# A change to a kernel

A Trainium2 kernel in Tile. Each change is traced through the code before it is run; then its result is given, and at the end why.

## The inputs

From the reference program:

~~~python
D_MODEL = 2048
BATCH = 1
SEQ = 256
DEPTH = 1
CHUNK = 64
Q_BLOCK = 128
D_PLE = 256
EPS = 1e-6
POOL_WIDTH = D_MODEL // 2
POOL_WINDOWS = (2, 4, 8, 16)
POOL_GROUPS = len(POOL_WINDOWS)
POOL_GROUP_WIDTH = POOL_WIDTH // POOL_GROUPS
V_HEAD = 128
MLA_HEADS = (D_MODEL // 2) // V_HEAD
MLA_WIDTH = MLA_HEADS * V_HEAD
QK_NOPE = 128
QK_ROPE = 64
QK_HEAD = QK_NOPE + QK_ROPE
Q_LORA = 512
KV_LORA = 512
ROPE_THETA = 10000.0
MIX_WIDTH = POOL_WIDTH + MLA_WIDTH
IN_COLS = POOL_WIDTH + Q_LORA + KV_LORA + QK_ROPE
PEER_HEADS = 8
PEER_NKEYS = 128
PEER_EXPERTS = PEER_NKEYS * PEER_NKEYS
PEER_DKEY = 256
PEER_HALF = PEER_DKEY // 2
PEER_TOPK = 16
PEER_TOK_BLOCK = 128
kernel_name = "hybrid_pool_mla_peer_ple"
_drawn_inputs = setup_inputs
def setup_inputs(seed: int = 0) -> dict:
    key = jax.random.key(seed)
    ks = jax.random.split(key, 24)
    f32 = jnp.float32
    def nrm(k, shape, scale):
        return jax.random.normal(k, shape, f32) * scale
    def gain(k, n):
        return 1.0 + 0.02 * jax.random.normal(k, (DEPTH, n), f32)
    x = jax.random.normal(ks[0], (BATCH, SEQ, D_MODEL), f32)
    p = jax.random.normal(ks[1], (DEPTH, BATCH, SEQ, D_PLE), f32)
    offs = jax.random.randint(ks[2], (BATCH, 1), 0, 4096, dtype=jnp.int32)
    positions = offs + jnp.arange(SEQ, dtype=jnp.int32)[None, :]
    return {
        "x": x,
        "p": p,
        "positions": positions,
        "mix_norm_gain": gain(ks[3], D_MODEL),
        "w_in": nrm(ks[4], (DEPTH, D_MODEL, IN_COLS), D_MODEL ** -0.5),
        "w_pool": nrm(ks[5], (DEPTH, POOL_GROUPS, POOL_GROUP_WIDTH, POOL_GROUP_WIDTH), POOL_GROUP_WIDTH ** -0.5),
        "pool_scale": 1.0 + 0.1 * jax.random.normal(ks[6], (DEPTH, POOL_WIDTH), f32),
        "q_lat_gain": gain(ks[7], Q_LORA),
        "kv_lat_gain": gain(ks[8], KV_LORA),
        "w_uq": nrm(ks[9], (DEPTH, Q_LORA, MLA_HEADS * QK_HEAD), Q_LORA ** -0.5),
        "w_ukv": nrm(ks[10], (DEPTH, KV_LORA, MLA_HEADS * (QK_NOPE + V_HEAD)), KV_LORA ** -0.5),
        "q_norm_gain": gain(ks[11], QK_HEAD),
        "k_norm_gain": gain(ks[12], QK_HEAD),
        "w_out": nrm(ks[13], (DEPTH, MIX_WIDTH, D_MODEL), MIX_WIDTH ** -0.5),
        "ffn_norm_gain": gain(ks[14], D_MODEL),
        "w_pq": nrm(ks[15], (DEPTH, D_MODEL, PEER_HEADS * PEER_DKEY), D_MODEL ** -0.5),
        "sub_k1": nrm(ks[16], (DEPTH, PEER_HEADS, PEER_NKEYS, PEER_HALF), PEER_HALF ** -0.5),
        "sub_k2": nrm(ks[17], (DEPTH, PEER_HEADS, PEER_NKEYS, PEER_HALF), PEER_HALF ** -0.5),
        "expert_u": nrm(ks[18], (DEPTH, PEER_EXPERTS, D_MODEL), D_MODEL ** -0.5),
        "expert_v": nrm(ks[19], (DEPTH, PEER_EXPERTS, D_MODEL), PEER_HEADS ** -0.5),
        "ple_norm_gain": gain(ks[20], D_MODEL),
        "w_ple_gate": nrm(ks[21], (DEPTH, D_MODEL, D_MODEL), D_MODEL ** -0.5),
        "w_ple_proj": nrm(ks[22], (DEPTH, D_PLE, D_MODEL), D_PLE ** -0.5),
    }
def setup_inputs(seed=0):
    import zlib
    import numpy as np
    out = dict(_drawn_inputs(seed))
    spreads = {}
    factors = {'mix_norm_gain': 3.13,
     'q_lat_gain': 8.0,
     'kv_lat_gain': 6.905,
     'q_norm_gain': 8.0,
     'k_norm_gain': 7.628,
     'ffn_norm_gain': 14.696,
     'ple_norm_gain': 64.0}
    for name, (base, spread) in spreads.items():
        noise = np.random.default_rng([zlib.crc32(name.encode()), seed]).standard_normal(out[name].shape)
        drawn = base * np.exp(spread * noise) if base else spread * noise
        out[name] = __import__('jax').numpy.asarray(drawn.astype(out[name].dtype))
    for name, factor in factors.items():
        out[name] = (out[name] * factor).astype(out[name].dtype)
    return out
~~~

## The kernel

This version passes the check below. Parts that the changes do not touch are left out, as marked.

~~~python
from collections import deque
import numpy as np
import concourse.bass as bass
import concourse.tile as tile
from concourse import mybir
F32 = mybir.dt.float32
F32R = mybir.dt.float32r
BF16 = mybir.dt.bfloat16
I32 = mybir.dt.int32
U32 = mybir.dt.uint32
AF = mybir.ActivationFunctionType
OP = mybir.AluOpType
AX = mybir.AxisListType
PSUM = bass.MemoryType.PSUM
DRAM = bass.MemoryType.DRAM
P = 128
T = 256
D = 2048
KT = D // P
EPS = 1e-6
NH = 8
NE = 128
TOPK = 16
NEG = -3.0e38
MASK = -1.0e30
CAPS = (32, 10, 22, 10, 23)
CLASSES = len(CAPS)
TILE0 = tuple(sum(CAPS[:c]) for c in range(CLASSES))
BLOCKS = ((0, 1), (0,), (0,), (1,), (1,))
# ... lines 30 to 41 stand in the diff
ROPE_THETA = 10000.0
class Feed:
    def __init__(self, nc, pool, units, loads=2, splits=2, on_pool=()):
        self.nc, self.pool, self.units = nc, pool, units
        self.loads, self.splits, self.on_pool = loads, splits, on_pool
        self.raw = {}
        self.parts = [(u, i) for u, (_, cols, parts, _) in enumerate(units) for i in range(parts)]
        self.ready = deque()
        self.n_load = self.n_split = self.n_got = 0
        self.end = len(units)
        self.scale = {}
    def load(self, upto):
        while self.n_load < min(upto + 1, self.end):
            src, cols, parts, by_part = self.units[self.n_load]
            if callable(src):
                self.raw[self.n_load] = src()
# ... lines 58 to 61 left out
            if by_part:
                for i in range(parts):
                    self.nc.scalar.dma_start(raw[:, i * w:(i + 1) * w], src[:, i * w:(i + 1) * w])
            else:
                self.nc.sync.dma_start(raw[:, :cols], src)
            self.raw[self.n_load] = raw
            self.n_load += 1
    def split(self, upto):
        while self.n_split < min(upto + 1, len(self.parts)):
            u, i = self.parts[self.n_split]
            if u >= self.end:
                break
            self.load(u)
            _, cols, parts, _ = self.units[u]
            w = cols // parts
            r = self.raw[u][:, i * w:(i + 1) * w]
            hi = self.pool.tile([P, 1024], F32R, name="hi", tag="hi")
            lo = self.pool.tile([P, 1024], F32R, name="lo", tag="lo")
            scale = self.scale[u]() if u in self.scale else None
            if scale is None:
                self.nc.scalar.copy(hi[:, :w], r)
                eng = self.nc.gpsimd if self.n_split in self.on_pool else self.nc.vector
                eng.tensor_tensor(lo[:, :w], r, hi[:, :w].bitcast(F32), op=OP.subtract)
            else:
                self.nc.scalar.activation(hi[:, :w], r, AF.Copy, scale=scale)
                self.nc.vector.scalar_tensor_tensor(lo[:, :w], r, scale, hi[:, :w].bitcast(F32),
                                                    op0=OP.mult, op1=OP.subtract)
            self.ready.append((hi[:, :w], lo[:, :w], w))
            self.n_split += 1
    def get(self):
        u, _ = self.parts[self.n_got]
        self.load(u + self.loads)
        self.split(self.n_got + self.splits)
        self.n_got += 1
        return self.ready.popleft()
def emit(tc, a):
# ... lines 98 to 101 left out
    def open_pool(**kw):
        cm = tc.tile_pool(bufs=1, **kw)
        return cm, cm.__enter__()
    def close(*cms):
        for cm in cms:
            cm.__exit__(None, None, None)
    const_cm, const = open_pool(name="const")
    strm_cm = tc.tile_pool(name="stream", bufs=3)
    strm = strm_cm.__enter__()
    ps_cm = tc.tile_pool(name="ps", bufs=8, space=PSUM)
    psp = ps_cm.__enter__()
# ... lines 113 to 117 left out
        return psp.tile([P, 512], F32, name="bank", tag="bank")
    units = []
    def unit(src, cols=2048, parts=2, by_part=False):
        units.append((src, cols, parts, by_part))
# ... lines 122 to 125 left out
            unit(a["w_in_kv"][c, g], 1152)
    for c in range(3):
        unit(a["w_uq"][c])
    for c in range(4):
        unit(a["w_ukv"][c])
    for c in range(2):
        for g in range(4):
            unit(a["w_in_p"][c, g])
    unit(a["w_pool"])
    for half in range(2):
        for n in range(4):
            for g in (2 * half, 2 * half + 1):
                unit(a["w_out"][n, g])
    for j in range(16):
        unit(a["w_pq"][j])
# ... lines 141 to 152 stand in the diff
        if START <= j < START + BETWEEN:
            of_scale[len(units)] = lambda n=j - START: vst["scale"](n)
            unit(lambda t=order[j - START]: vst["load"](*t))
    for n in range(4):
# ... lines 157 to 168 stand in the diff
            unit(a["w_gate"][n, g])
    feed = Feed(nc, strm, units)
    feed.end = held
    feed_v = Feed(nc, strm, [(lambda c=c, i=i: vst["load"](c, i), D, 2, False) for c, i in order[BETWEEN:]], loads=3,
                  on_pool=ON_POOL)
    feed.scale = of_scale
    feed_v.scale = {u: (lambda n=u + BETWEEN: vst["scale"](n)) for u in range(len(feed_v.units))}
    side = deque()
    def hook(n=1):
        for _ in range(n):
            if side:
                side.popleft()()
    def flush():
        while side:
            side.popleft()()
    def mm3(ps, ah, al, bh, bl, start, stop):
        pe.matmul(ps, ah, bh, start=start, stop=False)
        pe.matmul(ps, ah, bl, start=False, stop=False)
        pe.matmul(ps, al, bh, start=False, stop=stop)
    def split_scaled(hi, lo, src, scale):
        act.activation(hi, src, AF.Copy, scale=scale)
        dve.scalar_tensor_tensor(lo, src, scale, f32(hi), op0=OP.mult, op1=OP.subtract)
    def split(hi, lo, src):
        act.copy(hi, src)
        dve.tensor_tensor(lo, src, f32(hi), op=OP.subtract)
    def evac_scaled(dst, ps, scale):
        act.activation(dst, ps, AF.Copy, scale=scale)
    def tok_mm(kts, n, lhs, psl, after=None, t_major=False):
        lh, ll = lhs
        kts = list(kts)
        i = 0
        part = 0
        while i < len(kts):
            wh, wl, w = feed.get()
# ... lines 203 to 205 left out
            order = [(j, t) for j in range(k) for t in range(2)]
            if t_major:
                order = [(j, t) for t in range(2) for j in range(k)]
            for j, t in order:
# ... lines 210 to 214 left out
            (after or hook)(*((part,) if after else ()))
            part += 1
    def feat_mm(bh, bl, ps, after):
        for i in range(2):
            wh, wl, _ = feed.get()
# ... lines 220 to 230 left out
    h = [fr.tile([P, D], F32, name=f"h{t}") for t in range(2)]
    f1_cm, f1 = open_pool(name="front1")
    gx = f1.tile([P, 64 + T], F32, name="gx", tag="qkr", bufs=2)
    sp.dma_start(gx, a["gains_x0"])
    warm = f1.tile([P, 512], F32, name="warm", tag="junk", bufs=2)[:, 0:8]
# ... lines 236 to 241 left out
    def load_x(g):
        xr = f1.tile([P, 4, T], F32, name="xr", tag="xr", bufs=2)
# ... lines 244 to 249 left out
    def split_x(g, xr):
        for i in range(4):
            kt = 4 * g + i
            src = gx[:, 64:] if kt == 0 else xr[:, i, :]
            split_scaled(xH[:, kt, :], xL[:, kt, :], src, g_mix[:, kt:kt + 1])
# ... lines 255 to 264 left out
    def rsqrt_mean(dst, ss, n, tmp_pool):
        w = dst.shape[-1]
        v = tmp_pool.tile([P, 8], F32, name="rs_v", tag="rs_v", bufs=4)
        dve.tensor_scalar(v[:, :w], ss, 1.0 / n, EPS, op0=OP.mult, op1=OP.add)
        pool.tensor_tensor(dst, v[:, :w], nhalf[:, :w], op=OP.pow)
    zp = [f1.tile([P, 1024], F32, name=f"zp{t}", tag="zp", bufs=2) for t in range(2)]
# ... lines 271 to 274 left out
    def junk(n, dt=F32):
        return f1.tile([P, 512], F32, name="junk", tag="junk", bufs=2)[:, :n]
# ... lines 277 to 288 left out
    tok_mm(range(KT), 512, (xH, xL), psl, after=after_q)
# ... lines 290 to 301 left out
    zrow = f1.tile([P, 512], F32, name="zrow", tag="junk", bufs=2)[0:1, :T]
# ... lines 303 to 311 left out
    zl = [f1.tile([P, 1024], F32, name=f"zl{t}", tag="xr", bufs=2) for t in range(2)]
# ... lines 313 to 315 left out
    def x_norm():
        for t in range(2):
            dve.tensor_reduce(ss1[:, t:t + 1], ssx[:, t, :], axis=AX.X, op=OP.add)
        rsqrt_mean(rstd1, ss1, D, f1)
# ... lines 320 to 339 left out
    def tables(t):
# ... lines 341 to 355 left out
        sincos.append(sc)
    side.append(lambda: lat_stats(0))
    for cb in range(4):
        side.append(lambda cb=cb: lat_T(cb))
    side.append(lambda: tables(0))
    side.append(lambda: tables(1))
    for t in range(2):
        for q in (0, 2):
            side.append(lambda t=t, q=q: (x_stats(t, q), x_stats(t, q + 1)))
    side.append(x_norm)
# ... lines 366 to 379 left out
    for cb in range(4, 8):
        side.append(lambda cb=cb: lat_T(cb))
    lat_norm(0)
    side.append(lambda: (lat_stats(1), kr_stats()))
    side.append(lambda: lat_norm(1))
# ... lines 385 to 392 left out
    qrT = f1.tile([P, 4, T], F32, name="qrT", tag="xr", bufs=2)
    krT = f1.tile([P, 4, T], F32, name="krT", tag="xr", bufs=2)
# ... lines 395 to 398 left out
    qkr = [f1.tile([P, 2, NH, 64], F32, name=f"qkr{t}", tag="qkr", bufs=2) for t in range(2)]
    qr = [x[:, 0] for x in qkr]
    kr = [x[:, 1] for x in qkr]
    def rotary(dst, src, t, nh):
# ... lines 403 to 408 left out
        lo, hi = slice(0, 32), slice(32, 64)
        dve.tensor_tensor(t1[:, :, lo], src[:, :, lo], cb, op=OP.mult)
        dve.tensor_tensor(t1[:, :, hi], src[:, :, hi], cb, op=OP.mult)
        dve.tensor_tensor(t2[:, :, lo], src[:, :, hi], sb, op=OP.mult)
        dve.tensor_tensor(t2[:, :, hi], src[:, :, lo], sb, op=OP.mult)
        dve.tensor_tensor(dst[:, :, lo], t1[:, :, lo], t2[:, :, lo], op=OP.subtract)
        dve.tensor_tensor(dst[:, :, hi], t1[:, :, hi], t2[:, :, hi], op=OP.add)
# ... lines 416 to 433 left out
    def k_rot(t):
        kr1 = f1.tile([P, 1, 64], F32, name="krope", tag="krope", bufs=2)
# ... lines 436 to 439 left out
    for t in range(2):
        side.extend([lambda t=t: q_stats(t, 0), lambda t=t: q_stats(t, 1), lambda t=t: q_norm(t),
# ... lines 442 to 448 left out
    def head_T(j, nope, which):
        dst, gcol, src, rsrc, rdst = ((qT, 0, q3s, qr, qrT), (kT, 1, kvs, kr, krT))[which]
        pt = bank()
        if nope:
            for i in range(2):
                for t in range(2):
                    pe.transpose(pt[:, i * T + t * P:i * T + (t + 1) * P], src[t][:, 2 * j + i, 0:128], ident)
# ... lines 456 to 462 left out
    for t in range(2):
        side.extend([lambda t=t: k_stats(t, 0), lambda t=t: k_stats(t, 1), lambda t=t: k_norm(t),
                     lambda t=t: k_rot(t)])
    for j in range(4):
        for which in range(2):
            side.append(lambda j=j, which=which: (head_T(j, True, which), head_T(j, False, which)))
# ... lines 469 to 475 left out
    def softmax(s, out, mx, sm):
        dve.tensor_reduce(mx, s, axis=AX.X, op=OP.max)
# ... lines 478 to 482 left out
    def scores(j):
        sb = []
        for i in range(2):
# ... lines 486 to 496 left out
            sb.append((o0, o1))
        pp = f1.tile([P, 768], F32, name="pp", tag="qkr", bufs=2)
        for i in range(2):
            mx = f1.tile([P, 2], F32, name="mx", tag="mx", bufs=4)
            sm = f1.tile([P, 2], F32, name="sm", tag="sm", bufs=4)
            softmax(sb[i][0], pp[:, 384 * i:384 * i + P], mx[:, 0:1], sm[:, 0:1])
            softmax(sb[i][1], pp[:, 384 * i + P:384 * (i + 1)], mx[:, 1:2], sm[:, 1:2])
        probs[j] = pp
    pTs = {}
    def probs_T(j):
        pp = probs.pop(j)
        for i in range(2):
            pt = bank()
            for b in range(3):
                pe.transpose(pt[:, b * P:(b + 1) * P], pp[:, 384 * i + b * P:384 * i + (b + 1) * P], ident)
# ... lines 512 to 514 left out
    def heads_out(j):
# ... lines 516 to 523 left out
        split(yH[:, 8 + 2 * j:10 + 2 * j, :].rearrange("p a b -> p (a b)"),
# ... lines 525 to 528 left out
    for c in range(8):
# ... lines 530 to 533 left out
        split(dH[:, c, :], dL[:, c, :], pt[:, :T])
# ... lines 535 to 537 left out
    for i in range(2):
        wh, wl, _ = feed.get()
# ... lines 540 to 551 left out
    def w_out_half(half, n, after=None):
# ... lines 553 to 557 left out
    for j in range(4):
        def after_heads(part, j=j):
            if part == 1:
                probs_T(j)
            elif part == 3:
# ... lines 563 to 569 left out
    gt_cm, gt = open_pool(name="gt", side="right")
# ... lines 571 to 577 left out
    over = gt.tile([P, 4], F32, name="over")
# ... lines 579 to 583 left out
    sel_cm, sel = open_pool(name="sel", side="right")
# ... lines 585 to 592 left out
    hd = dramp.tile([2, P, D], F32, name="hd")
# ... lines 594 to 611 left out
    for n in range(4):
        w_out_half(1, n)
        if n < 3:
            side.extend([lambda n=n: h_T(n, 0), lambda n=n: h_T(n, 1), lambda n=n: h_stats(n)])
    flush()
    def h_end(step):
# ... lines 618 to 620 left out
        else:
            h_stats(3)
            for t in range(2):
                dve.tensor_reduce(ss2[:, t:t + 1], ssh[:, t, :], axis=AX.X, op=OP.add)
                sp.dma_start(hd[t], h[t])
            rsqrt_mean(rstd2, ss2, D, f2)
    ones = f2.tile([P, P], F32, name="ones")
    pool.memset(ones, 1.0)
    def make_R():
        pt = bank()
        for t in range(2):
            dg = f2.tile([P, P], F32, name="dg", tag="dg", bufs=2)
# ... lines 633 to 635 left out
    def make_xn(kt):
        dve.tensor_tensor(hg[:, kt, :], hg[:, kt, :], R, op=OP.mult)
        split(xnH[:, kt, :], xnL[:, kt, :], hg[:, kt, :])
# ... lines 639 to 646 left out
    def top16(vals, idx, src, n):
        rest = sel.tile([P, 256], F32, name="rest", tag="rest", bufs=2)
        dve.max(vals[:, 0:8], src)
        dve.match_replace(rest[:, :n], vals[:, 0:8], src, NEG)
        dve.max(vals[:, 8:16], rest[:, :n])
        dve.max_index(idx[:, 0:8], vals[:, 0:8], src)
        dve.max_index(idx[:, 8:16], vals[:, 8:16], rest[:, :n])
    def select_keys(t, hh, half):
        top16(v12[t][:, half, hh, :], i12[t][:, half, hh, :], ssb[t][:, hh, half, :], P)
    def select_pairs(t, hh):
        cand = sel.tile([P, TOPK, TOPK], F32, name="cand", tag="cand", bufs=2)
# ... lines 658 to 666 left out
    def lookup(t, half, h0):
        hs = slice(h0, h0 + 4)
        eq = sel.tile([P, 4 * TOPK, TOPK], F32, name="eq", tag="eq", bufs=1)
# ... lines 670 to 674 left out
        dve.tensor_reduce(e12[t][:, half, hs, :].rearrange("p h k -> p (h k)"), eq, axis=AX.X, op=OP.add)
    gate = {}
    def gates(t):
        g = sel.tile([P, NH, TOPK], F32, name="g", tag="g", bufs=2)
        sm = sel.tile([P, NH], F32, name="gsm", tag="gsm", bufs=2)
        dve.tensor_tensor(g, vs[t], vs[t][:, :, 0:1].to_broadcast([P, NH, TOPK]), op=OP.subtract)
        act.activation(g, g, AF.Exp)
        dve.tensor_reduce(sm, g, axis=AX.X, op=OP.add)
# ... lines 683 to 685 left out
    def slots_T(t):
# ... lines 687 to 692 left out
        rest = sel.tile([P, P], F32, name="grest", tag="grest")
        part = sel.tile([P, P], BF16, name="gpart", tag="gpart")
        dve.tensor_copy(rest, pt[:, 2 * P:3 * P])
        for i in range(3):
            dve.tensor_copy(part, rest)
            if i < 2:
                dve.tensor_copy(gT[:, i, ts, :], part[:, :, None].to_broadcast([P, P, 2]))
                dve.tensor_tensor(rest, rest, part, op=OP.subtract)
# ... lines 701 to 704 left out
    def key_scores(j):
# ... lines 706 to 711 left out
        if j % 4 == 3:
# ... lines 713 to 716 left out
            for hh in (h0, h0 + 1):
                for t in range(2):
                    side.extend([lambda t=t, hh=hh: select_keys(t, hh, 0), lambda t=t, hh=hh: select_keys(t, hh, 1),
                                 lambda t=t, hh=hh: select_pairs(t, hh)])
    for j in range(16):
        ps = bank()
        def after_pq(part, j=j):
            if j == 0:
                h_end(0)
            else:
                key_scores(j - 1)
                hook()
        feat_mm(hgH, hgL, ps, after_pq)
        qp = f2.tile([P, T], F32, name="qp", tag="qp", bufs=2)
# ... lines 731 to 734 left out
        elif j == 1:
# ... lines 736 to 740 left out
    st = {"tiles": 0, "groups": 0, "wk": None, "CB": None, "n_used": 0, "n_list": 0, "oh": deque(),
          "pace": 0.0, "vp": None, "asked": 0, "due": deque()}
    cms = {}
    onehots = {}
    def open_wk():
        close(sel_cm)
        cms["wk"], st["wk"] = open_pool(name="wk", side="right")
        cms["B"], pB = open_pool(name="actB", side="right")
# ... lines 749 to 751 left out
    def group_hots(g):
        wk = st["wk"]
        onehots[g] = []
        sh = [P, 2, 64, 2]
        for u in range(2):
            tk = 4 * g + 2 * u
            oo = wk.tile([P, 4, 2, P], BF16, name="oo", tag="oo", bufs=3)
            m1 = wk.tile([P, 2, P], BF16, name="m1", tag="m1")
# ... lines 760 to 765 left out
            for i in range(2):
                evac_scaled(oo[:, 2, i], m1[:, i], gT2[:, tk + i:tk + i + 1])
                onehots[g].append((oo[:, 3, i], [oo[:, k, i] for k in range(3)]))
    def group(g):
# ... lines 770 to 776 left out
            m = min(max(st["tiles"] - base, 0), 64)
# ... lines 778 to 781 left out
        st["groups"] += 1
    def u_done(j, ps):
        C = CA if j < 64 else st["CB"]
        dst = C[:, j % 64, :]
        c = 4 * st["groups"]
        if c < T:
            act.activation(dst[:, c:], ps[:, c:T], AF.Gelu_apprx_tanh)
        if c > 0:
            tmp = st["wk"].tile([P, T], F32, name="gl", tag="gl")
            act.activation(tmp[:, :c], ps[:, :c], AF.Gelu_apprx_tanh)
            dve.tensor_tensor(dst[:, :c], tmp[:, :c], dst[:, :c], op=OP.mult)
        st["tiles"] += 1
    coef_rows = (coefD[1:1 + P * N0, :].rearrange("(p i) t -> p i t", i=N0),
                 coefD[1 + P * N0:, :].rearrange("(p i) t -> p i t", i=NE - N0))
    spans = deque([(8 * i, 8 * i + 8) for i in range(15)] + [(120, 124), (124, 126), (126, 127), (127, 128)])
    def write_coefs(eng):
        lo, hi = spans.popleft()
        C, b = (CA, 0) if lo < 64 else (st["CB"], 64)
        rows, r = (coef_rows[0], 0) if lo < N0 else (coef_rows[1], N0)
        eng.dma_start(rows[:, lo - r:hi - r, :], C[:, lo - b:hi - b, :])
    def kept(n, name):
        return st["wk"].tile([P, n], F32, name=name, tag="oo", bufs=3)
    def ring(shape, dt, name):
        return st["vp"].tile(shape, dt, name=name, tag="lt", bufs=3)
    def used(lo, hi, b):
        if "used" not in st:
            ut = kept(512, "used")
            st["used"] = ut[:, 0:2 * P].rearrange("p (b i) -> p b i", b=2)
            st["k1"] = ut[:, 2 * P:3 * P].bitcast(BF16).rearrange("p (k c) -> p k c", c=2)
            pool.iota(st["k1"], pattern=[[1, P], [0, 2]], base=1, channel_multiplier=0,
                      allow_small_or_imprecise_dtypes=True)
        C, o = (CA, 0) if lo < 64 else (st["CB"], 64)
        nz = gT.rearrange("p a t c -> p (a t c)")[:, :(hi - lo) * P].rearrange("p (i t) -> p i t", t=P)
        tc.keep_in_program_order(dve.tensor_single_scalar(
            nz, C[:, lo - o:hi - o, b * P:(b + 1) * P], 0.0, op=OP.not_equal))
        tc.keep_in_program_order(dve.tensor_reduce(st["used"][:, b, lo:hi], nz, axis=AX.X, op=OP.add))
        st["n_used"] = hi
    def open_vp():
# ... lines 820 to 826 stand in the diff
        st["cb"] = ct[:, 0:CLASSES * P].rearrange("p (c i) -> p c i", c=CLASSES)
        st["tot"] = e1T.rearrange("p (c i) k -> p c (i k)", c=4)
        st["tot4"] = e2T.rearrange("p (c i) k -> p c (i k)", c=4)[:, 0]
        st["ones"], st["tri"] = ct[:, 6 * P:6 * P + 1], ct[:, 7 * P:8 * P]
        pool.memset(st["cb"], 0.0)
        pool.memset(st["ones"], 1.0)
        pool.memset(st["tri"], 1.0)
        pool.affine_select(out=st["tri"], in_=st["tri"], compare_op=OP.is_gt, fill=0.0, base=0,
                           pattern=[[1, P]], channel_multiplier=-1)
        lt = kept(512, "lf")
        st["lf"] = lt[:, 0:2 * NL].rearrange("p (a n) -> p a n", a=2)
        st["lohi"] = lt[:, 2 * NL:2 * NL + 2 * P].bitcast(BF16).rearrange("p (a i c) -> p a i c", a=2, c=2)
    def classes(s):
        lo, hi = STAGES[s:s + 2]
        w = hi - lo
        m = st["used"][:, :, lo:hi]
        cf = ring([P, 2, P], F32, "cf")
        one = gT2.rearrange("p (b i) -> p b i", b=2)[:, :, :w]
        st["cf"] = [cf[:, 0, :w], m[:, 0], one[:, 0], m[:, 1], one[:, 1]]
        st["pos"] = cf[:, 1, :w]
        dve.tensor_scalar(one, m, 1.0, None, op0=OP.is_equal)
        dve.tensor_scalar(m, m, 0.0, None, op0=OP.is_gt)
        dve.tensor_tensor(cf[:, 0, :w], m[:, 0], m[:, 1], op=OP.mult)
        dve.tensor_tensor(m, m, cf[:, 0:1, :w].to_broadcast([P, 2, w]), op=OP.subtract)
        dve.tensor_tensor(one, one, m, op=OP.mult)
        dve.tensor_tensor(m, m, one, op=OP.subtract)
        dve.tensor_copy(st["cb"][:, 0, lo:hi], cf[:, 0, :w])
        for b in range(2):
            dve.tensor_copy(st["cb"][:, 1 + 2 * b, lo:hi], m[:, b])
            dve.tensor_copy(st["cb"][:, 2 + 2 * b, lo:hi], one[:, b])
    def total(c):
        return st["tot"][:, c] if c < 4 else st["tot4"]
    def totals(s):
        tt = bank()
        for c in range(CLASSES):
            pe.matmul(tt[:, c:c + 1], st["cb"][:, c], st["ones"], start=True, stop=True)
        act.copy(st["tot"], tt[:, 0:4, None].to_broadcast([P, 4, P]))
        act.copy(st["tot4"], tt[:, 4:5].to_broadcast([P, P]))
    def ranks(s):
        lo, hi = STAGES[s:s + 2]
        st["rank"] = bank()
        w = hi - lo
        for c in range(CLASSES):
            r = st["rank"][:, c * w:(c + 1) * w]
            pe.matmul(r, st["tri"], st["cb"][:, c, lo:hi], start=True, stop=False)
            pe.matmul(r, total(c), st["tri"][:, lo:hi], start=False, stop=True)
    def places(s):
        lo, hi = STAGES[s:s + 2]
        w = hi - lo
        pos = st["pos"]
        okt = ring([P, 2, P], F32, "ok")
        ok, tmp = okt[:, 0, :w], okt[:, 1, :w]
        for c in range(CLASSES):
# ... lines 880 to 886 stand in the diff
            if c:
                dve.tensor_tensor(pos, pos, tmp, op=OP.add)
        dve.tensor_scalar(pos, pos, -1.0, None, op0=OP.add)
    def places2(s):
        lo, hi = STAGES[s:s + 2]
        w = hi - lo
        lt = ring([P, 2, P], I32, "lhi")
        lhi = lt[:, :, :w]
        dve.tensor_copy(lhi[:, 1], st["pos"])
        dve.tensor_single_scalar(lhi[:, 0], lhi[:, 1], P - 1, op=OP.bitwise_and)
        dve.tensor_single_scalar(lhi[:, 1], lhi[:, 1], 7, op=OP.arith_shift_right)
        dve.tensor_copy(st["lohi"][:, :, :w], lhi[:, :, :, None].to_broadcast([P, 2, w, 2]))
        st["list"] = bank()
    def places3(s):
        cf = st["cf"]
        for c in (0, 2, 3, 4):
# ... lines 903 to 910 stand in the diff
            sh = [P, 4, n // 2, 2]
# ... lines 912 to 918 stand in the diff
        dve.tensor_tensor(pairs(oh[:, 0]), pairs(oh[:, 0]),
# ... lines 920 to 928 stand in the diff
            st["n_list"] += 1
    def list_end(s):
        into_list(s)
        out = st["list"][:, :2 * NL].rearrange("p (a n) -> p a n", a=2)
        if s == 0:
            dve.tensor_copy(st["lf"], out)
        else:
            dve.tensor_tensor(st["lf"], out, st["lf"], op=OP.add)
    def indices(i):
        v1, i2 = st["lf"][:, 0, :NT], st["lf"][:, 1, :NT]
        rows = ring([P, 2, NT], F32, "rows")
        rv, rc = rows[:, 0], rows[:, 1]
        late = ring([P, NT], F32, "late")
        dve.scalar_tensor_tensor(rv, v1, float(P), i2, op0=OP.mult, op1=OP.add)
        dve.tensor_scalar(rv, rv, -float(P), 0.0, op0=OP.add, op1=OP.max)
        dve.tensor_scalar(late, i2, float(NE - 2 * N0), float((P - 1) * N0), op0=OP.mult, op1=OP.add)
        dve.scalar_tensor_tensor(late, v1, N0 + 0.5, late, op0=OP.is_gt, op1=OP.mult)
        dve.scalar_tensor_tensor(rc, i2, float(N0), v1, op0=OP.mult, op1=OP.add)
        dve.tensor_tensor(rc, rc, late, op=OP.add)
        for b, seg in enumerate((rc[:, TILE0[1]:TILE0[3]], rc[:, TILE0[3]:NT])):
# ... lines 949 to 968 stand in the diff
        else:
            raw = strm.tile([P, D], F32, name="raw", tag="raw")
        vst["n"] += 1
        pool.indirect_dma_start(out=raw, out_offset=None, in_=a["V"],
                                in_offset=bass.IndirectOffsetOnAxis(ap=row(c, i, 0), axis=0))
        return raw
    vst["load"] = load_v
    half_rows = coefD.rearrange("r (b t) -> (r b) t", b=2)
    def coef_load(c, i):
# ... lines 978 to 985 stand in the diff
    def coef_split(cr):
        n = vst["ready"]
        vst["ready"] += 1
        ch = st["vp"].tile([P, T], F32R, name="ccH", tag="ccH", bufs=3)
        if order[n][0] in SINGLE:
            scales[n] = st["vp"].tile([P, 1], F32, name="cs", tag="cs", bufs=4)
            dve.tensor_reduce(scales[n], cr, axis=AX.X, op=OP.add)
            dve.tensor_single_scalar(ch[:, :P], cr, 0.0, op=OP.not_equal)
            return ch, None
        w = cr.shape[-1]
        cl = st["vp"].tile([P, T], F32R, name="ccL", tag="ccL", bufs=3)
        split(ch[:, :w], cl[:, :w], cr)
        return ch, cl
    def scale_of(n):
        while vst["ready"] <= n:
            while not crs:
                hook()
            ccs.append(coef_split(crs.popleft()))
        return scales.get(n)
    vst["scale"] = scale_of
    crs, ccs, acc = deque(), deque(), [None, None]
    turns = [[j for j, (c, _) in enumerate(order) if t in BLOCKS[c]] for t in range(2)]
    def first_coefs():
        while spans[0][0] < STAGES[1]:
            write_coefs(sp)
        crs.extend(coef_load(*order[n]) for n in range(3))
    def last_tile(after):
        ch, cl = ccs.popleft()
        parts = [feed_v.get() for _ in range(2)]
# ... lines 1015 to 1021 left out
    def v_tile(n, f, after=lambda i: None):
        c = order[n][0]
        if n + 3 < NT:
            crs.append(coef_load(*order[n + 3]))
        scale_of(min(n + 1, NT - 1))
        ch, cl = ccs.popleft()
        for i in range(2):
            vh, vl, _ = f.get()
            for t in BLOCKS[c]:
                if acc[t] is None:
                    acc[t] = [bank() for _ in range(4)]
                ts = slice(t * P, (t + 1) * P) if c == 0 else slice(0, P)
                for q in range(2):
                    ns = slice(512 * q, 512 * (q + 1))
                    out, begin, end = acc[t][2 * i + q], n == turns[t][0], n == turns[t][-1]
                    if cl is None:
                        pe.matmul(out, ch[:, ts], vh[:, ns], start=begin, stop=False)
                        pe.matmul(out, ch[:, ts], vl[:, ns], start=False, stop=end)
                    else:
                        mm3(out, ch[:, ts], cl[:, ts], vh[:, ns], vl[:, ns], start=begin, stop=end)
            after(i)
    CA = None
    def u_hook(*_):
        st["pace"] += 1.75 if st["wk"] and st["groups"] < 64 else 1.0
        while st["pace"] >= 1.0:
            hook()
            st["pace"] -= 1.0
    for j in range(NE):
        ps = bank()
        if j == 0:
            def after_u0(part):
                key_scores(15)
            feat_mm(xnH, xnL, ps, after_u0)
            close(f2_cm, f_cm)
            cms["A"], pA = open_pool(name="actA")
            CA = pA.tile([P, 64, T], F32, name="CA")
            for t in range(2):
                side.append(lambda t=t: decode(t))
                for half in range(2):
                    for h0 in (0, 4):
                        side.append(lambda t=t, half=half, h0=h0: lookup(t, half, h0))
                side.append(lambda t=t: gates(t))
                side.append(lambda t=t: slots_T(t))
            side.append(open_wk)
            side.append(lambda: group_hots(0))
            for g in range(64):
                side.append(lambda g=g: group(g))
                if g + 1 < 64:
                    side.append(lambda g=g: group_hots(g + 1))
# ... lines 1071 to 1073 left out
        if st["groups"] == 64:
            while st["asked"] < 120 and st["asked"] + 8 <= j + 1:
                for b in range(2):
                    side.append(lambda lo=st["asked"], b=b: used(lo, lo + 8, b))
                st["asked"] += 8
                if st["asked"] in STAGES:
                    st["due"].append(STAGES.index(st["asked"]) - 1)
            if j % 2 == 0 and spans[0][1] + 2 <= st["tiles"]:
                write_coefs(sp)
            if st["vp"] is None and spans[0][0] >= 64 and st["n_used"] >= 64:
                open_vp()
            if st["vp"] is not None and st["due"]:
                s = st["due"].popleft()
                side.extend(stage_tasks(s))
                if s == 0:
                    side.extend([lambda: indices(0), first_coefs])
        if j == NE - 2:
            side.extendleft(lambda b=b: used(120, 127, b) for b in range(2))
        u_hook()
        if START <= j < START + BETWEEN:
            v_tile(j - START, feed, lambda i: u_hook() if i else None)
    flush()
    feed.load(held - 1)
# ... lines 1097 to 1103 stand in the diff
    def proj(n, between=lambda: None):
        psl = [bank(), bank()]
        wh, wl, _ = feed.get()
        for kt in range(2):
            for t in range(2):
                ts, ns = slice(t * P, (t + 1) * P), slice(512 * kt, 512 * (kt + 1))
                mm3(psl[t], pH[:, kt, ts], pL[:, kt, ts], wh[:, ns], wl[:, ns], start=kt == 0, stop=kt == 1)
            if kt == 0:
                between()
        for t in range(2):
            yield lambda t=t: act.copy(pp[t][:, 512 * n:512 * (n + 1)], psl[t])
# ... lines 1115 to 1140 stand in the diff
        h2 = [pl.tile([P, D], F32, name=f"h2{t}") for t in range(2)]
        for t in range(2):
# ... lines 1143 to 1159 stand in the diff
            feed.load(held + 1)
    def tail(acc, pl, h2, last, filler):
        sse = pl.tile([P, 2, 4], F32, name="sse")
        ss3 = pl.tile([P, 2], F32, name="ss3")
        rstd3 = pl.tile([P, 2], F32, name="rstd3")
        gH = s2.tile([P, KT, T], F32R, name="gH", tag="yH")
        gL = s2.tile([P, KT, T], F32R, name="gL", tag="yL")
        def add_values(n, ts=range(2)):
            for t in ts:
                hs = h2[t][:, 512 * n:512 * (n + 1)]
                dve.tensor_tensor(hs, acc[t][n], hs, op=OP.add)
        def h2_stats(n):
            for t in range(2):
                jk = pl.tile([P, 512], F32, name="junk3", tag="junk3", bufs=2)
                act.activation(jk, h2[t][:, 512 * n:512 * (n + 1)], AF.Square, accum_out=sse[:, t, n:n + 1])
# ... lines 1175 to 1185 left out
        def rstd():
            for t in range(2):
                dve.tensor_reduce(ss3[:, t:t + 1], sse[:, t, :], axis=AX.X, op=OP.add)
            rsqrt_mean(rstd3, ss3, D, pl)
# ... lines 1190 to 1192 left out
        in_order = tc.manual_schedule(engines={mybir.EngineType.PE, mybir.EngineType.DVE, mybir.EngineType.Activation})
        in_order.__enter__()
# ... lines 1195 to 1197 left out
        for n in range(4):
# ... lines 1199 to 1201 left out
            if n == 0:
                in_order.__exit__(None, None, None)
            for t in range(2):
                for q in range(2 if n == 3 else 1):
                    w = 256 if n == 3 else 512
                    o = pl.tile([P, 512], F32, name="o", tag="o", bufs=4)[:, :w]
                    cs = slice(512 * n + w * q, 512 * n + w * (q + 1))
                    act.activation(o, psl[t][:, w * q:w * (q + 1)], AF.Sigmoid, scale=rstd3[:, t:t + 1])
                    dve.tensor_tensor(o, o, pp[t][:, cs], op=OP.mult)
                    dve.tensor_tensor(o, o, h2[t][:, cs], op=OP.add)
                    (sp if n == 3 and t == 1 and q == 1 else act).dma_start(a["out"][t * P:(t + 1) * P, cs], o)
    def last_adds(add_values):
        def after(t):
            if t == 0:
                feed.split(feed.n_got)
            for n in range(2):
                add_values(n, [t])
            if t == 1:
                feed.split(feed.n_got + 1)
        last_tile(after)
    tail(acc, pl, h2, last_adds, lambda: proj_all(3))
    close(e_cm)
    def all_values():
        fb_cm, fb = open_pool(name="fb", side="right")
# ... lines 1226 to 1234 left out
        for rows, i0 in ((coef_rows[0], 0), (coef_rows[1], N0)):
            with tc.For_i(0, rows.shape[1], 1) as j:
                raw = fb.tile([P, D], F32, name="fraw")
# ... lines 1238 to 1240 left out
                vh = fb.tile([P, D], F32R, name="fvh")
                vl = fb.tile([P, D], F32R, name="fvl")
                split(vh, vl, raw)
                ch = fb.tile([P, T], F32R, name="fch")
                cl = fb.tile([P, T], F32R, name="fcl")
                split(ch, cl, cr)
# ... lines 1247 to 1256 left out
    with tc.If(n_over > 0):
# ... lines 1258 to 1260 left out
        for n in range(4):
            for g in range(4):
                again.append((a["w_gate"][n, g], 2048, 2, False))
# ... lines 1264 to 1270 left out
    close(cms["V"], cms["wk"], gt_cm, s2_cm, dram_cm, ps_cm, strm_cm, const_cm)
# ... lines 1272 to 1278 left out
    return np.ascontiguousarray(m.reshape(4, 2, P, T).transpose(2, 1, 0, 3), dtype=np.float32)
def _layout(inp):
# ... lines 1281 to 1288 left out
    d = {
# ... lines 1290 to 1293 left out
        "gains_x0": c(np.concatenate([
            col(i["mix_norm_gain"][0], 16), col(i["ffn_norm_gain"][0], 16), col(i["ple_norm_gain"][0], 16),
            col(i["q_lat_gain"][0], 4), col(i["kv_lat_gain"][0], 4), col(i["pool_scale"][0], 8), x.T[0:P]], axis=1)),
        "rope_gain": c(np.broadcast_to(np.stack([i["q_norm_gain"][0, 128:], i["k_norm_gain"][0, 128:]])[None],
                                       (P, 2, 64))),
        "nope_gain": c(np.stack([i["q_norm_gain"][0, :128], i["k_norm_gain"][0, :128]], axis=1)),
# ... lines 1300 to 1318 left out
def kernel(**inputs):
# ... lines 1320 to 1326 left out
    aps["out"] = nc.dram_tensor("out_h", (T, D), F32, kind="ExternalOutput").ap()
    with tile.TileContext(nc, schedule_with_timeline_sim=True) as tc:
        with tc.manual_schedule(engines={mybir.EngineType.SP}):
            emit(tc, aps)
    r = _run(nc, [{f"in_{k}": v for k, v in arrays.items()}], core_ids=[0])
    return r.results[0]["out_h"].reshape(1, T, D)
~~~

## The check

Each version is built for the chip and then run in the instruction-level simulator with its race detector on. The run must end, and the outputs must be finite and agree with the reference within bounds. A version can fail by a data race, a semaphore race, a deadlock, NaN or inf, wrong values, a read of memory that it has not written, or a refusal by the build. The simulator fills memory that was never written with NaN and refuses most reads of bytes that still belong to an earlier tile. Tile gives a tile its slot at its first write; tiles of one tag take their slots in the order in which the code first writes them, while other ready work may be reordered; a deadlock over slots is found when the kernel is built.

## Change 1, to the kernel above

~~~diff
--- before.py
+++ after.py
@@ -30,12 +30,12 @@
 SINGLE = (2, 4)
 NT = sum(CAPS)
 ROWS = NE * P
-STAGES = (0, 96, 120, 128)
+STAGES = (0, 88, 128)
 N0 = STAGES[1]
-EARLY = {1: 6, 2: 15}
+EARLY = (19, 5, 13, 5, 13)
 BETWEEN = 11
 START = 116
-FREE = 17
+H2 = 21
 ON_POOL = (1, 2)
 NL = NT + NT % 2
 WINDOWS = (2, 4, 8, 16)
@@ -141,12 +141,6 @@
     vst = {"n": 0, "ready": 0}
     scales = {}
     order = [(2, i) for i in range(BETWEEN)]
-    rest = {1: 0, 2: BETWEEN}
-    while any(rest[c] < EARLY[c] for c in rest):
-        for c in rest:
-            if rest[c] < EARLY[c]:
-                order.append((c, rest[c]))
-                rest[c] += 1
     of_scale = {}
     for j in range(NE):
         unit(a["U"][j])
@@ -157,12 +151,12 @@
         if n == 3:
             held = len(units)
         unit(a["w_proj"][n], 1024, 1)
-    todo = [[EARLY.get(c, 0), CAPS[c] - (c == 0)] for c in range(CLASSES)]
-    total = [n - k for k, n in todo]
-    while any(k < n for k, n in todo):
-        c = max(range(CLASSES), key=lambda c: (todo[c][1] - todo[c][0]) / total[c])
-        order.append((c, todo[c][0]))
-        todo[c][0] += 1
+    for lows, highs in (((0, 0, BETWEEN, 0, 0), EARLY), (EARLY, (CAPS[0] - 1,) + CAPS[1:])):
+        todo = [[lo, hi] for lo, hi in zip(lows, highs)]
+        while any(k < n for k, n in todo):
+            c = max(range(CLASSES), key=lambda c: (todo[c][1] - todo[c][0]) / max(highs[c] - lows[c], 1))
+            order.append((c, todo[c][0]))
+            todo[c][0] += 1
     order.append((0, CAPS[0] - 1))
     for n in range(4):
         for g in range(4):
@@ -820,7 +814,8 @@
         close(cms["A"])
         cms["V"], vp = open_pool(name="vp")
         st["vp"] = vp
-        st["pr"] = vp.tile([P, 2 * T], F32, name="pr")
+        st["pp"] = [vp.tile([P, D], F32, name=f"pp{t}") for t in range(2)]
+        st["pr"] = st["pp"][1][:, :2 * T]
         sp.dma_start(st["pr"], a["pT"])
         vst["idx"] = [vp.tile([P, 2, NT], I32, name=f"idx{i}") for i in range(2)]
         ct = kept(512, "ct").bitcast(BF16)
@@ -880,7 +875,7 @@
             r = st["rank"][:, c * w:(c + 1) * w]
             cf = st["cf"][c]
             dve.scalar_tensor_tensor(ok, r, CAPS[c] * P - 0.5, cf, op0=OP.is_lt, op1=OP.mult)
-            if c in EARLY and s > 0:
+            if s > 0:
                 dve.scalar_tensor_tensor(ok, r, EARLY[c] * P - 0.5, ok, op0=OP.is_gt, op1=OP.mult)
             dve.tensor_tensor(cf, cf, ok, op=OP.subtract)
             dve.scalar_tensor_tensor(tmp if c else pos, r, TILE0[c] * P + 1.0, ok, op0=OP.add, op1=OP.mult)
@@ -903,8 +898,7 @@
             dve.tensor_tensor(cf[1], cf[1], cf[c], op=OP.add)
         dve.tensor_reduce(over[:, s:s + 1], cf[1], axis=AX.X, op=OP.max)
     def columns(s, k):
-        if s < 2:
-            into_list(s)
+        into_list(s, 1)
         j = k - STAGES[s]
         lohi = st["lohi"]
         def among(a, n):
@@ -912,7 +906,7 @@
             return (iotab[:, :n].rearrange("p (i c) -> p i c", c=2)[:, None].to_broadcast(sh),
                     a[:, :, None, :].to_broadcast(sh))
         ol = ring([P, 4, P], BF16, "ol")
-        oh = st["vp"].tile([P, 2, 4, NL], BF16, name="oh", tag="oh", bufs=2)
+        oh = st["vp"].tile([P, 2, 4, NL], BF16, name="oh", tag="oh", bufs=3)
         dve.tensor_tensor(pairs(ol), *among(lohi[:, 0, j:j + 4], P), op=OP.is_equal)
         dve.tensor_tensor(pairs(oh[:, 0]), *among(lohi[:, 1, j:j + 4], NL), op=OP.is_equal)
         dve.tensor_scalar(oh[:, 1], oh[:, 0], i2col, None, op0=OP.mult)
@@ -920,9 +914,9 @@
                           st["k1"][:, k:k + 4, None, :].to_broadcast([P, 4, NL // 2, 2]), op=OP.mult)
         for i in range(4):
             st["oh"].append((ol[:, i], oh[:, :, i]))
-    def into_list(s):
+    def into_list(s, keep=0):
         out = st["list"][:, :2 * NL].rearrange("p (a n) -> p a n", a=2)
-        while st["oh"]:
+        while len(st["oh"]) > 4 * keep:
             ol, oh = st["oh"].popleft()
             k = st["n_list"]
             pe.matmul(out, ol, oh, start=(k == STAGES[s]), stop=(k == STAGES[s + 1] - 1))
@@ -949,20 +943,20 @@
             dve.tensor_scalar(seg, seg, 2.0, float(b), op0=OP.mult, op1=OP.add)
         dve.tensor_copy(vst["idx"][i], rows)
     def set_flag():
-        dve.tensor_reduce(over[:, 3:4], over[:, 0:3], axis=AX.X, op=OP.max)
+        dve.tensor_reduce(over[:, 3:4], over[:, 0:2], axis=AX.X, op=OP.max)
         pt = bank()
         pe.matmul(pt[0:1, 0:1], over[:, 3:4], over[:, 3:4], start=True, stop=True)
         dve.tensor_copy(flag, pt[0:1, 0:1])
     def stage_tasks(s):
         lo, hi = STAGES[s:s + 2]
-        out = [lambda f=f: f(s) for f in (classes, totals, ranks, places, places2, places3)]
+        out = [lambda f=f: f and f(s) for f in (classes, None, totals, None, ranks, None, places, places2, places3)]
         for k in range(lo, hi, 4):
             out.append(lambda k=k: columns(s, k))
-        out.append(lambda: list_end(s))
+        out += [lambda: None, lambda: list_end(s)]
         return out
     def row(c, i, which):
         n = TILE0[c] + i
-        return vst["idx"][0 if i < EARLY.get(c, 0) else 1][:, which, n:n + 1]
+        return vst["idx"][0 if i < EARLY[c] else 1][:, which, n:n + 1]
     def load_v(c, i):
         if vst["n"] < BETWEEN + 3 or vst["n"] % 2:
             raw = st["vp"].tile([P, D], F32, name="vraw", tag="vraw", bufs=3)
@@ -978,8 +972,8 @@
         w = T if c == 0 else P
         cr = st["vp"].tile([P, T], F32, name="cr", tag="cr", bufs=4)
         src = coefD if c == 0 else half_rows
-        if i < EARLY.get(c, 0):
-            src = src[0:2 * (1 + P * N0), :]
+        if i < EARLY[c]:
+            src = src[0:(1 if c == 0 else 2) * (1 + P * N0), :]
         pool.indirect_dma_start(out=cr[:, :w], out_offset=None, in_=src,
                                 in_offset=bass.IndirectOffsetOnAxis(ap=row(c, i, 1), axis=0))
         return cr[:, :w]
@@ -1097,7 +1091,7 @@
     while spans:
         write_coefs(sp)
     vp = st["vp"]
-    pp = [vp.tile([P, D], F32, name=f"pp{t}") for t in range(2)]
+    pp = st["pp"]
     pH = vp.tile([P, 2, T], F32R, name="pH")
     pL = vp.tile([P, 2, T], F32R, name="pL")
     split(pH.rearrange("p a b -> p (a b)"), pL.rearrange("p a b -> p (a b)"), st["pr"])
@@ -1115,26 +1109,14 @@
     def proj_all(n):
         for f in proj(n):
             f()
-    s = len(STAGES) - 2
     feed_v.load(2)
-    in_order = tc.manual_schedule(engines={mybir.EngineType.PE, mybir.EngineType.DVE, mybir.EngineType.Activation})
-    in_order.__enter__()
-    proj_all(0)
     for b in range(2):
         used(127, 128, b)
-    classes(s)
-    out = list(proj(1, lambda: totals(s)))
-    feed_v.split(0)
-    for f in out:
-        f()
-    out = list(proj(2, lambda: ranks(s)))
-    places(s)
-    places2(s)
-    feed_v.split(1)
-    columns(s, 120)
-    columns(s, 124)
-    for f in out:
-        f()
+    for n in range(3):
+        proj_all(n)
+        feed_v.split(n)
+    side.extend(stage_tasks(1))
+    side.extend([lambda: indices(1), set_flag])
     close(cms["B"])
     e_cm, pl = open_pool(name="ple", side="right")
     def load_h2(pl):
@@ -1143,17 +1125,8 @@
             sp.dma_start(h2[t], hd[t])
         return h2
     for j in range(BETWEEN, NT - 1):
-        v_tile(j, feed_v)
-        if j == BETWEEN:
-            list_end(s)
-            indices(1)
-        elif j == FREE + 8:
-            places3(s)
-        elif j == NT // 2:
-            set_flag()
-        if j == FREE:
-            in_order.__exit__(None, None, None)
-        if j == FREE + 4:
+        v_tile(j, feed_v, lambda i: hook())
+        if j == H2:
             h2 = load_h2(pl)
         elif j == NT - 6:
             feed.end = len(units)
~~~

### Trace

1. Hunks in order.
- Constants: `STAGES = (0, 88, 128)`, so `N0` is 88; `EARLY = (19, 5, 13, 5, 13)`, one entry per class; `H2 = 21` replaces `FREE`.
- `order`: after eleven class 2 tiles, two rounds over all five classes.
- `open_vp`: the two `pp` tiles move here; `st["pr"]` becomes a view of `pp[1]`.
- `places`: the `EARLY` filter covers every class when `s > 0`.
- `columns`/`into_list`: one batch of four stays queued; tag `oh` goes from 2 to 3 buffers.
- `set_flag`: reads `over[:, 0:2]`.
- `stage_tasks`: empty tasks are added.
- `row`, `load_v`/`coef_load`: the split by `EARLY` covers every class.
- Before the V loop: the manual in-order block and the hand-placed last stage go; `stage_tasks(1)`, `indices(1)` and `set_flag` go into `side`.
- V loop: `v_tile(j, feed_v, lambda i: hook())` drains `side`.

2. Counts. The first 11 tiles, then 19+5+2+5+13 = 44, then 12+5+9+5+10 = 41, then one more, make 97 = `NT`. Each slot occurs once. The divisor `max(highs[c] - lows[c], 1)` is never zero. The first 11 entries exist before the unit loop indexes them.

3. Do the coefficient rows still match `N0 = 88`? `spans` breaks at multiples of 8, so none straddles 88. For v1 > 88, `rc` is i2·88 + v1 − 48·i2 + 127·88 = 40·i2 + v1 + 11176. The layout gives 1 + 128·88 + 40·i2 + (v1 − 89), the same number. An early slot is filled from v1 ≤ 88, so it lies inside `src[0:... * (1 + P * N0), :]`, doubled for the half rows. The indices agree.

4. Does stage 0 become due? `asked` reaches 88 at j = 87, and `STAGES.index(88) - 1` is 0. That stage's 33 tasks plus `indices(0)` and `first_coefs` have longer than the previous start at 96 gave before the first V unit. Value 120 is no longer in `STAGES`, and 128 is never asked, so stage 1 is queued only after the U loop.

5. Does the kept batch disturb the `lt` ring of three? The third `columns` call first emits the matmuls of the first batch, then takes its `ol`; the fourth reuses the first batch's slot, whose readers are already emitted. `list_end` drains with `keep=0`, so `stop` falls at k = 87 and k = 127. This suspicion fails.

6. `pp` and `pr`. `sp.dma_start(st["pr"], a["pT"])` writes `pp[1][:, :512]`; the `split` into `pH`, `pL` reads it before `proj(0)` overwrites those columns, and Tile tracks that as a write after a read. Space: `pr` saves 2048 bytes, and the third `oh` costs 2·4·98·2 = 1568. `pp` was previously written while pool B was still open, too, so the peak does not grow from it.

7. `over` now has columns 0 and 1 written by `places3(0)` and `places3(1)`, and the reduce reads just those. `ranks` needs 5·88 = 440 columns, then 200, within one bank.

8. PSUM is the remaining question. `psp` has `bufs=8` under the single tag `bank`, each tile [P, 512] F32, which is 2 KiB; the Trainium skill's PSUM page gives eight 2 KiB banks per partition, so the pool is all of PSUM. `acc[t] = [bank() for _ in range(4)]` takes four banks per token block. Tiles 0 to 10 are class 2, `BLOCKS[2] = (0,)`, so they hold four. Which tile opens `acc[1]`?

9. Run the first new `order` round by hand: `todo` is [0,19], [0,5], [11,13], [0,5], [0,13], and all ratios equal 1.0. `max` returns the first, c = 0. So `order[11] = (0, 0)` and `BLOCKS[0] = (0, 1)`. In `v_tile(11)`, i = 0 writes `acc[1][0]` and `[1]`, i = 1 writes `[2]` and `[3]`. All eight banks are then accumulators.

10. When does stage 1 ask for a bank? `side` is empty after `flush()`, then receives classes, empty, totals, empty, ranks, and so on. Two hooks run per V tile: at j = 11, classes and the empty task; at j = 12, i = 0, `totals(1)`, whose `tt = bank()` is a ninth tile. Could an earlier hook run it? `scale_of` hooks only when `crs` is empty, and `v_tile(10)` already appended the load of `order[13]`; besides, the `feed_v.split(n)` calls come before the `side.extend`. No earlier trip exists.

11. Can the scheduler still write `tt` first? First writes of one tag keep the code's order, so `tt` follows the eight accumulators. Its slot needs one of them released. Each is read only after its last turn: `end` is `n == turns[t][-1]`, and both blocks share the final tile `(0, 31)`. `add_values` reads them in the tail.

12. Do the accumulators need stage 1? Tiles 55 to 96 have i ≥ `EARLY[c]`, so `row` selects `vst["idx"][1]`. That is written by `indices(1)`, which reads `st["lf"]`, which needs `list_end(1)`, whose matmuls use positions from `ranks(1)`, which needs `total(c)` from `totals(1)`. The 23 tasks are emitted by about tile 22, ahead of `coef_load(*order[55])` at tile 52, so the reads do depend on them. The circle is closed: `tt` waits for an accumulator, the accumulator for late V tiles, those for `idx[1]`, and `idx[1]` for `tt`.

13. A check against the old version, which also called `set_flag` with eight accumulators held: its bank feeds only `flag`, which no V tile needs, so it can slide past the end. Its `totals`, `ranks` and `st["list"]` banks were taken before the V loop, and tiles 11 to 20 were classes 1 and 2 only, block 0, leaving four banks free until `list_end`. The removed block was what kept stage 1 clear of the accumulators.

14. Weighing: indices, rows, rings and space hold up. The slot circle is independent of data and timing and shows when slots are allotted at build. The expected result is a deadlock over PSUM slots, before any simulation.

Verdict before the run: it deadlocks (chance of passing: 4 in 100).

### Result

The version deadlocked.

~~~text
DeadlockException: Deadlock detected!
Tile bank_14957 (needed by I-14958, InstMatmult from kernel.py::857) is waiting for a slot of tag 'bank' (without tag= or offset=, a tile's tag is its name) of pool 'ps' (bufs=8); all of that tag's slots are held by bank_13800, bank_13801, bank_13802, bank_13803, bank_14897, bank_14898, bank_14899, bank_14900.
If the tiles on a line above must be live at the same time, raise bufs= for their tag or give some of them another tag.
  line 1301, in kernel: with tile.TileContext(nc, schedule_with_timeline_sim=True) as tc:
~~~

## Trying a fix

Steps 9 to 12 found it: `bank_14957` is `totals(1)`'s `tt`, and the eight holders 13800 to 13803 and 14897 to 14900 are `acc[0]` and `acc[1]`. The repair must finish stage 1 while only `acc[0]` is open; seven early tiles of block 0 allow that.

~~~diff
--- before.py
+++ after.py
@@ -152,5 +152,6 @@
             held = len(units)
         unit(a["w_proj"][n], 1024, 1)
-    for lows, highs in (((0, 0, BETWEEN, 0, 0), EARLY), (EARLY, (CAPS[0] - 1,) + CAPS[1:])):
+    first = (0, EARLY[1], EARLY[2], 0, 0)
+    for lows, highs in (((0, 0, BETWEEN, 0, 0), first), (first, EARLY), (EARLY, (CAPS[0] - 1,) + CAPS[1:])):
         todo = [[lo, hi] for lo, hi in zip(lows, highs)]
         while any(k < n for k, n in todo):
@@ -1126,5 +1127,5 @@
         return h2
     for j in range(BETWEEN, NT - 1):
-        v_tile(j, feed_v, lambda i: hook())
+        v_tile(j, feed_v, lambda i: hook(2))
         if j == H2:
             h2 = load_h2(pl)
~~~

Tiles 11 to 17 are now five of class 1 and two of class 2, all block 0. Four tasks per tile drain the 23 tasks within tile 16, and `acc[1]` opens at tile 18. Stage 1 and `set_flag` take four banks beside `acc[0]`, which fits even if all overlap. The order still holds 97 slots, and tile 55 is still the first that needs `idx[1]`. The remaining risk is a ring fault that the deadlock hid. Chance of passing: 85 in 100.

The patched version passed the check.

The patch cures the fault for the check; it was not run on a chip. "Must finish stage 1" is too strong: the banks that `idx[1]` depends on need only be first written before `acc[1]`. By count, the new order with `hook()` reaches the third `columns`, whose `into_list` is the first to write `st["list"]`, at tile 16, so `hook(2)` may be unneeded; neither hunk ran alone. It gives up five-class mixing in tiles 11 to 17 and packs stage 1 tighter. A `flush()` after the `side` extensions would be another place; it was not run.

## Why change 1 failed

`psp` has eight slots, and both accumulator sets keep theirs to the last tiles. Work that the later V tiles depend on therefore needs its banks first written before the second set opens. The rule comes from the message and the code's slot count. The first kernel was protected by classes 1 and 2 in tiles 11 to 20, all block 0, with the last stage's `totals` and `ranks` emitted before the loop.

On a chip. The build stops while the instructions are being ordered, so no program exists and nothing reaches a chip.

The trace in hindsight. Steps 9 to 12 decided it.

Step 13 has two false statements. "`st["list"]` banks were taken before the V loop": there `columns` skips `into_list` for s = 2, so that bank's first write is in `list_end`, called after `v_tile(11)`. "The removed block was what kept stage 1 clear": the block held stage 2, while stage 1 was queued in the U loop, and the patched version passes without the block. Block 0 alone in the first tiles after tile 10 is the common protection.

Step 3's "`spans` breaks at multiples of 8" is false for the last breaks, 124, 126 and 127; 88 is still a break, so its conclusion stands. Step 4 leaves open how many hooks run per U tile, since part of that loop is left out. The patched version keeps the lines that steps 3 to 7 judge, and it passed.

To carry over. When a change reorders tiles or moves work into a hook queue, find the first tile at which long-lived accumulators fill every PSUM slot. Check that whatever those accumulators' later inputs need has taken its own bank before that tile.
